# A change to a kernel

A Trainium2 kernel in Tile. Each change is traced through the code before it is run; then its result is given, and at the end why.

## The inputs

From the reference program:

~~~python
D_MODEL = 1024
BATCH = 1
SEQ = 512
DEPTH = 1
CTX_LEN = 256
GRID_W = 64
W_R = 1280
H_R = 5
BW = W_R // H_R
LRU_C = 8.0
CONV_R = 4
CONV_R_LEFT = 2
W_G = 1024
H_G = 8
GC = W_G // H_G
CHUNK = 128
D_FF = 2816
N_MOD = 6
EPS = 1e-6
OFF_RX = 0
OFF_RG = OFF_RX + W_R
OFF_U = OFF_RG + W_R
OFF_V = OFF_U + W_G
OFF_GR = OFF_V + W_G
OFF_GG = OFF_GR + D_MODEL
N_IN = OFF_GG + D_MODEL
kernel_name = "hybrid_rglru_gmlp_convffn_diffusion_block"
_first_inputs = setup_inputs
_narrow_inputs = setup_inputs
~~~

The reference program's inputs, by name, type and shape:

~~~text
x: float32 [1, 512, 1024]
c: float32 [1, 1024]
ctx: float32 [1, 256, 1024]
c_ctx: float32 [1024]
w_mod: float32 [1, 1024, 6144]
b_mod: float32 [1, 6144]
g_norm1: float32 [1, 1024]
w_in: float32 [1, 1024, 6656]
conv_w: float32 [1, 4, 1280]
conv_b: float32 [1, 1280]
lru_lam: float32 [1, 2, 1280]
lru_wa: float32 [1, 2, 5, 256, 256]
lru_ba: float32 [1, 2, 1280]
lru_wx: float32 [1, 2, 5, 256, 256]
lru_bx: float32 [1, 2, 1280]
g_v: float32 [1, 1024]
w_s: float32 [1, 8, 128, 128]
b_s: float32 [1, 128, 8]
w_pr: float32 [1, 1280, 1024]
w_pg: float32 [1, 1024, 1024]
w_out: float32 [1, 1024, 1024]
g_norm2: float32 [1, 1024]
w_up: float32 [1, 1024, 5632]
ffn_conv_w: float32 [1, 3, 3, 2816]
ffn_conv_b: float32 [1, 2816]
w_down: float32 [1, 2816, 1024]
g_final: float32 [1024]
~~~

## The kernel

This version passes the check below. Parts that the changes do not touch are left out, as marked.

~~~python
from contextlib import ExitStack
from itertools import count
import numpy as np
import concourse.bass as bass
import concourse.tile as tile
from concourse import mybir
from concourse.masks import make_identity
from concourse._compat import with_exitstack
F32 = mybir.dt.float32
F32R = mybir.dt.float32r
AF = mybir.ActivationFunctionType
ALU = mybir.AluOpType
PSUM = bass.MemoryType.PSUM
P = 128
D = 1024
T = 512
TC = 256
TT = T + TC
KD = D // P
W_R = 1280
NR = W_R // P
NH = 5
NG = 8
D_FF = 2816
NF = D_FF // P
GRID_W = 64
ROWS = T // GRID_W
EPS = 1e-6
BLK = 1024
NFIRST = 2
GR_AT = {4: (2, 3), 5: (4, 5, 6, 7)}
LEAD = 1
WARM = 24
CTX_AT = 3
STAGES = ((0, 12), (12, 22))
_cols = {}
_n = 0
for _name, _w in (
    ("bmod", 48), ("g1", 8), ("g2", 8), ("convw", 40), ("convb", 10),
    ("lam", 20), ("ba", 20), ("bx", 20), ("gv", 8), ("ffw", NF * 9), ("ffb", NF),
):
    _cols[_name] = _n
    _n += _w
NS = _n
class Weights:
    def __init__(self, tc, raw, hl, ahead):
        self.tc, nc = tc, tc.nc
        self.nc, self.raw, self.hl, self.ahead = nc, raw, hl, ahead
        self.boost = 0
        self.behind = self.last = None
        self.chain = None
        self.units = []
        self.blocks = []
        self.loaded = 0
        self.split = 0
        self.taken = 0
        self.tiles = {}
    def queued(self, dma):
        if self.chain is not None:
            if self.last is not None:
                self.chain(dma, self.last)
            self.last = dma
    def add(self, src, sizes, on_pool=False, extra=False):
        u = len(self.units)
        self.units.append((src, sum(sizes)))
        at = 0
        for n in sizes:
            self.blocks.append((u, at, n, on_pool, extra))
            at += n
    def load(self, u):
        while self.loaded <= u:
            src, n = self.units[self.loaded]
            t = self.raw.tile([P, 2 * BLK], F32, tag="raw", name=f"raw{self.loaded}")
            self.queued(self.nc.sync.dma_start(t[:, :n], src))
            self.tiles[self.loaded] = t
            self.loaded += 1
        return self.tiles[u]
    def prepare(self, upto):
        nc = self.nc
        while self.split <= min(upto, len(self.blocks) - 1):
            u, at, n, on_pool, extra = self.blocks[self.split]
            r = self.load(u)[:, at : at + n]
            hl = self.extra if extra else self.hl
            h = hl.tile([P, n], F32R, tag="wh", name=f"wh{self.split}")
            l = hl.tile([P, n], F32R, tag="wl", name=f"wl{self.split}")
            cast = nc.scalar.copy(h[:, :n], r)
            if self.behind is not None:
                self.behind(cast)
            eng = nc.gpsimd if on_pool else nc.vector
            eng.tensor_tensor(l[:, :n], r, h[:, :n].bitcast(F32), op=ALU.subtract)
            self.tiles["b", self.split] = (h, l)
            self.split += 1
    def take(self, ahead=None):
        i = self.taken
        self.taken += 1
        with self.tc.high_priority(offset=self.boost):
            self.prepare(i + (self.ahead if ahead is None else ahead))
        return self.tiles.pop(("b", i))
@with_exitstack
def hybrid_block(ctx: ExitStack, tc: tile.TileContext, a: dict, out: bass.AP):
    nc = tc.nc
    def pool(name, bufs=1, side="left"):
        return tc.tile_pool(name=name, bufs=bufs, side=side, reuse_waits="tile")
    def opened(name, bufs=1, side="left"):
        stack = ExitStack()
        return stack, stack.enter_context(pool(name, bufs, side))
# ... lines 107 to 109 left out
    ps = ctx.enter_context(tc.tile_pool(name="ps", bufs=6, space=PSUM))
    psx = ctx.enter_context(tc.tile_pool(name="psx", bufs=1, space=PSUM))
    auxs = count()
    def after(ins, other):
        tc.add_manual_dep(ins.ins, other.ins.name,
                          mybir.DependencyInfo(mybir.DependencyClass.NoSync, mybir.DependencyReason.DATA), reason="order")
        return ins
    def mm_tile(name):
        return ps.tile([P, T], F32, tag="mm", name=name)
    def aux_tile(name, slot=None):
        slot = next(auxs) % 2 if slot is None else slot
        return psx.tile([P, T], F32, tag=f"aux{slot}", name=name)
    def mm3(o, wh, wl, xh, xl, first, last):
        nc.tensor.matmul(o, wh, xh, start=first, stop=False)
        nc.tensor.matmul(o, wh, xl, start=False, stop=False)
        nc.tensor.matmul(o, wl, xh, start=False, stop=last)
    W = Weights(tc, wraw, whl, ahead=2)
    FW = (4 + NFIRST) * P
    for k in range(2):
        W.add(a["w_first"][0][:, k * FW : (k + 1) * FW], [FW], extra=True)
    for i in range(1, 4):
        W.add(a["w_first"][i], [FW] * 2, extra=True)
    def add_tiles(name, j, n=BLK, **kw):
        W.add(a[name][j], [n, n], **kw)
    for h in range(1, NH + 1):
# ... lines 135 to 143 left out
    for i in range(4):
        add_tiles("w_v", i)
    for i in range(5):
        add_tiles("w_pr", i)
    for jp in range(4):
        add_tiles("w_u", jp)
    for jp in range(4):
        add_tiles("w_gg", jp)
        add_tiles("w_pg", jp)
    for i in range(4):
        add_tiles("w_out", i)
    for i0, i1 in STAGES:
        for i in range(i0, i1):
            add_tiles("w_up", i, on_pool=i <= 1, extra=i == 0)
        for hf in range(2):
            for i in range(i0 // 2, i1 // 2):
                W.add(a["w_down"][hf, i], [BLK])
    sm = glob.tile([P, NS], F32, name="sm")
    def col(name, i, n=1):
        o = _cols[name] + i
        return sm[:, o : o + n]
    ident = glob.tile([P, P], F32, name="ident")
    make_identity(nc, ident)
    ones = glob.tile([P, P], F32, name="ones")
    nc.gpsimd.memset(ones, 1.0)
    cbx = glob.tile([P, D], F32, name="cbx")
    sc = glob.tile([P, KD], F32, name="sc")
    eps = glob.tile([P, 1], F32, name="eps")
    nc.gpsimd.memset(eps, EPS)
    inverse, roots = {}, {}
    def rstd_of(p, ss, tag, n=1, bias=None):
        r = p.tile([P, n], F32, tag=f"{tag}r", name=f"{tag}r", bufs=2)
        roots[tag] = nc.scalar.activation(r, ss, AF.Sqrt, scale=1.0 / D, bias=eps if bias is None else bias)
        inverse[tag] = nc.vector.reciprocal(r, r)
        return r
    def spread_rows(o, r, n):
        for t in range(n):
            mm = nc.tensor.matmul(o[:, t * P : (t + 1) * P], r[:, t : t + 1].to_broadcast([P, P]), ident,
                                  start=True, stop=True)
        return mm
    hxp, hx_pool = opened("hx")
    hxh = hx_pool.tile([P, KD, T], F32R, name="hxh")
    hxl = hx_pool.tile([P, KD, T], F32R, name="hxl")
    rxp, rx_pool = opened("rx", side="right")
    hch = rx_pool.tile([P, KD, TC], F32R, name="hch")
    hcl = rx_pool.tile([P, KD, TC], F32R, name="hcl")
    exp, W.extra = opened("whl1", bufs=KD, side="right")
    rx_ps, rg_ps = {}, {}
    with pool("pro", side="right") as pro:
        crow = pro.tile([2 * KD, P], F32, name="crow")
        W.chain = after
        W.queued(nc.sync.dma_start(crow, a["c_row"]))
        wms = {}
        def load_mod(k):
            wms[k] = pro.tile([P, 2, KD, P], F32, tag="wm", name=f"wm{k}", bufs=3)
            W.queued(nc.sync.dma_start(wms[k].rearrange("p s k c -> p (s k c)"), a["w_mod01"][k]))
        xin = pro.tile([P, KD, T], F32, name="xin")
        cin = pro.tile([P, KD, TC], F32, name="cin")
# ... lines 202 to 209 left out
        sig = pro.tile([2 * KD, P], F32, name="sig")
        nc.scalar.activation(sig, crow, AF.Sigmoid)
        rooted = nc.scalar.activation(pro.tile([2 * KD, 1], F32, name="root"), sig[:, 0:1], AF.Sqrt)
        nc.vector.tensor_tensor(sig, sig, crow, op=ALU.mult)
        c32 = pro.tile([P, KD, 32], F32, name="c32")
        nc.gpsimd.memset(c32, 0.0)
        warm = mm_tile("warm")
        ahead = None
        psc = mm_tile("psc")
        for n in range(WARM):
            if n == WARM // 4:
                ahead = after(nc.tensor.transpose(psc[:, : 2 * KD], sig, ident[: 2 * KD, : 2 * KD]), ahead)
            mm = nc.tensor.matmul(warm[:, :P], ident, ones, start=True, stop=True)
            ahead = after(mm, ahead) if ahead else mm
        nc.vector.tensor_copy(c32[:, :, 0:2], psc[:, : 2 * KD].rearrange("p (n k) -> p k n", n=2))
        copied = nc.vector.tensor_copy(sc, psc[:, :KD])
        sel = pro.tile([P, 2, 2], F32, name="sel")
        quarters = ident.rearrange("p (s h c) -> p s h c", s=2, h=2)
        nc.gpsimd.tensor_tensor(sel, quarters[:, :, 0, 0:2], quarters[:, :, 1, 0:2], op=ALU.add)
        bm1 = pro.tile([P, KD, 2], F32, name="bm1")
        mss = {}
        def mod_cols(k, behind):
            pm = aux_tile(f"pm{k}", 1)
            for kk in range(KD // 2):
                for s in range(2):
                    for h in range(2):
                        at = 64 * s + 32 * h
                        mm = nc.tensor.matmul(pm[at : at + 32, :P], c32[:, 4 * h + kk, :], wms[k][:, s, 4 * h + kk, :],
                                              start=kk == 0, stop=kk == KD // 2 - 1, tile_position=(0, at))
                        if kk == 0 and s == 0 and h == 0:
                            after(mm, behind)
            rows = pro.tile([P, P], F32, tag="mrow", name=f"mrow{k}", bufs=2)
            nc.scalar.copy(rows, pm[:, :P])
            nc.tensor.matmul(pm[:, P : P + 4], rows, sel.rearrange("p s n -> p (s n)"), start=True, stop=True)
            ms = mss[k] = pro.tile([P, 2, 2], F32, tag="ms", name=f"ms{k}", bufs=KD)
            nc.vector.tensor_tensor(ms, pm[:, P : P + 4].rearrange("p (s n) -> p n s", s=2),
                                    bm1[:, k].unsqueeze(1).to_broadcast([P, 2, 2]), op=ALU.add)
            nc.vector.tensor_scalar(ms[:, :, 1], ms[:, :, 1], col("g1", k), None, op0=ALU.mult)
        rb = pro.tile([P, TT], F32, name="rb")
        ones1 = ones[:, 0:1]
        def norm_sums(name, x, r0, n, gate=lambda ins, k: ins):
            sqs = pro.tile([P, r0], F32, name=f"sqs{name}")
            gate(nc.scalar.activation(sqs, x[:, 0, :], AF.Square), 0)
            for k in range(1, KD):
                q = pro.tile([P, T], F32, tag="sq", name=f"sq{name}{k}", bufs=3)[:, :r0]
                gate(nc.scalar.activation(q, x[:, k, :], AF.Square), k)
                add = nc.vector.tensor_tensor(sqs, sqs, q, op=ALU.add)
                if name == "x" and k == 1:
                    after(add, copied)
            pss = aux_tile(f"pss{name}", 0)
            for t in range(n):
                mm = nc.tensor.matmul(pss[:, t : t + 1], sqs[:, t * P : (t + 1) * P], ones1, start=True, stop=True)
            r = rstd_of(pro, pss[:, :n], f"n1{name}", n)
            prb = aux_tile(f"rb{name}", 0)[:, :r0]
            return prb, spread_rows(prb, r, n), mm
        prb, _, summed = norm_sums("x", xin, T, T // P, lambda ins, j: after(ins, rooted))
        hxs = [roots["n1x"]]
        W.behind = lambda cast: after(cast, hxs[-1])
        turned = inverse["n1x"]
        after(nc.vector.tensor_copy(bm1[:, :, 0], col("bmod", 0, KD)), turned)
        after(nc.vector.tensor_scalar(bm1[:, :, 1], col("bmod", KD, KD), 1.0, None, op0=ALU.add), turned)
        mod_cols(0, summed)
        gr_ps = {j: mm_tile(f"gr{j}") for j in range(NFIRST)}
        for j in range(2):
            rx_ps[j] = mm_tile(f"rx{j}")
            rg_ps[j] = mm_tile(f"rg{j}")
        starts = {}
        def products(k, wh, wl, outs):
            xs = ((hxh[:, k, :], hxl[:, k, :]), (hch[:, k, :], hcl[:, k, :]))
            for o, j, n in outs:
                c = slice(j * P, (j + 1) * P)
                for m, (w, x) in enumerate(((wh, xs[n][0]), (wh, xs[n][1]), (wl, xs[n][0]))):
                    first, last = k == 0 and m == 0, k == KD - 1 and m == 2
                    mm = nc.tensor.matmul(o, w[:, c], x, start=first and (n == 0 or j == 0), stop=last and (n == 0 or j == 1))
                    if (first or last) and n:
                        if j:
                            after(mm, shared)
                        shared = mm
                        if first and not j:
                            starts["c"] = mm
            return mm
        OUTS = [(rx_ps[j], j, 0) for j in range(2)] + [(rg_ps[j], 2 + j, 0) for j in range(2)]
        OUTS += [(gr_ps[j], 4 + j, 0) for j in range(NFIRST)]
        PARTS = ((xin, TC, TT, hxh, hxl), (cin, 0, TC, hch, hcl))
        def mod_h(k, n, spread=None):
            src, lo, hi, dh, dl = PARTS[n]
            x, sh = src[:, k, :], mss[k][:, n, 0:1]
            nc.vector.scalar_tensor_tensor(x, x, mss[k][:, n, 1:2], rb[:, lo:hi] if spread is None else spread,
                                           op0=ALU.mult, op1=ALU.mult)
            act = nc.scalar.activation(dh[:, k, :], x, AF.Identity, bias=sh)
            if n == 0:
                hxs.append(act)
            nc.vector.scalar_tensor_tensor(dl[:, k, :], x, sh, dh[:, k, :].bitcast(F32), op0=ALU.add, op1=ALU.subtract)
# ... lines 303 to 305 left out
        blks, ready = [], 0
        for k in range(KD):
# ... lines 308 to 317 left out
            if k == 0:
                W.queued(nc.sync.dma_start(cin.rearrange("p k t -> p (k t)"), a["ctx"]))
            mm = products(k, *blks[k], OUTS[:1])
            if k + 1 < KD:
                mod_cols(k + 1, mm)
                mod_h(k + 1, 0)
            last = products(k, *blks[k], OUTS[1:])
            if k == CTX_AT + 1:
                cprb, _, _ = norm_sums("c", cin, TC, TC // P, lambda ins, j: after(ins, hxs[CTX_AT + 1 + j // 4]))
                normed = nc.scalar.copy(rb[:, :TC], cprb)
            if k > CTX_AT + 1:
                for _ in range(3):
                    if ready < KD:
                        mod_h(ready, 1)
                        ready += 1
        rxc = aux_tile("rxc", 0)
        COUTS = [(rxc[:, j * TC : (j + 1) * TC], j, 1) for j in range(2)]
        for k in range(KD):
            products(k, *blks[k], COUTS)
        after(starts["c"], last)
        for j in range(2):
            rx_ps[j] = (rx_ps[j], COUTS[j][0])
        W.prepare(KD + 1)
        W.chain = W.behind = None
    exp.close()
    W.boost = 1000
    amp, am_pool = opened("am")
    am = am_pool.tile([P, KD, T], F32, name="am")
    for j, pg in gr_ps.items():
        gated = nc.scalar.activation(am[:, j, :], pg, AF.Sigmoid)
    with pool("cb") as cp:
        cs = cp.tile([P, D], F32, name="cs")
# ... lines 350 to 352 left out
    yr = yr_pool.tile([P, NR, T], F32, name="yr")
    def gemm(o, blk, xh, xl, nk=KD):
        wh, wl = blk
        for k in range(nk):
            c = slice(k * P, (k + 1) * P)
            mm3(o, wh[:, c], wl[:, c], xh[:, k, :], xl[:, k, :], k == 0, k == nk - 1)
    lam = col("lam", 0, 20)
    nsp8 = glob.tile([P, 20], F32, name="nsp8")
    sp4 = glob.tile([P, 20], F32, name="sp4")
    with pool("lamp") as lp:
        z = lp.tile([P, 20], F32, name="z")
        s = lp.tile([P, 20], F32, name="s")
        s2 = lp.tile([P, 20], F32, name="s2")
        q = lp.tile([P, 20], F32, name="q")
        after(nc.vector.scalar_tensor_tensor(z, lam, -1.0, lam, op0=ALU.mult, op1=ALU.max), inverse["n1c"])
        after(nc.scalar.activation(z, z, AF.Exp, scale=-1.0), gated)
# ... lines 369 to 380 left out
    lru = rxp.enter_context(pool("lru", side="right"))
    PADW = 2 + TC + 2 + T + 1
    CW = PADW - 3
    XO = TC + 2
    pads = []
    for i in range(2):
        t = lru.tile([P, PADW], F32, name=f"pad{i}")
# ... lines 388 to 392 left out
    def rx_head(h):
        if h > 0:
            for jj in range(2):
                j = 2 * h + jj
                blk = W.take()
                rx_ps[j] = (mm_tile(f"rx{j}"), mm_tile(f"rxc{j}")[:, :TC])
                gemm(rx_ps[j][0], blk, hxh, hxl)
                gemm(rx_ps[j][1], blk, hch, hcl)
        xr[h] = lru.tile([P, 2, TT], F32, tag="xr", name=f"xr{h}", bufs=2)
        xrh[h] = lru.tile([P, 2, TT], F32R, tag="xrh", name=f"xrh{h}")
        xrl[h] = lru.tile([P, 2, TT], F32R, tag="xrl", name=f"xrl{h}")
        for jj in range(2):
            j = 2 * h + jj
            px, pc = rx_ps.pop(j)
            pad = pads[jj]
            nc.scalar.copy(pad[:, 2 : 2 + TC], pc)
            nc.scalar.copy(pad[:, 4 + TC : 4 + TC + T], px)
            acc = lru.tile([P, CW], F32, tag="cacc", name=f"cacc{j}", bufs=1)
            nc.vector.tensor_scalar(acc, pad[:, 0:CW], col("convw", 4 * j), col("convb", j),
                                    op0=ALU.mult, op1=ALU.add)
            for k in (1, 2):
                nc.vector.scalar_tensor_tensor(acc, pad[:, k : k + CW], col("convw", 4 * j + k), acc,
                                               op0=ALU.mult, op1=ALU.add)
            for lo, n, at in ((0, TC, 0), (XO, T, TC)):
                nc.vector.scalar_tensor_tensor(xr[h][:, jj, at : at + n], pad[:, lo + 3 : lo + 3 + n],
                                               col("convw", 4 * j + 3), acc[:, lo : lo + n],
                                               op0=ALU.mult, op1=ALU.add)
            nc.scalar.copy(xrh[h][:, jj, :], xr[h][:, jj, :])
            nc.vector.tensor_tensor(xrl[h][:, jj, :], xr[h][:, jj, :], xrh[h][:, jj, :].bitcast(F32),
                                    op=ALU.subtract)
    def rg_head(h):
        for jj in range(2):
            j = 2 * h + jj
            if h > 0:
                rg_ps[j] = mm_tile(f"rg{j}")
                gemm(rg_ps[j], W.take(), hxh, hxl)
            rgs[j] = lru.tile([P, T], F32, tag="rg", name=f"rgs{j}", bufs=3)
            nc.scalar.activation(rgs[j], rg_ps.pop(j), AF.Gelu_apprx_tanh)
    def gates_head(h):
        r, i, av = {}, {}, {}
        for d in range(2):
            wh, wl = W.take()
            for jj in range(2):
# ... lines 436 to 438 left out
                r[u] = lru.tile([P, TT], F32, tag="r", name=f"r{h}{u}", bufs=4)
                i[u] = lru.tile([P, TT], F32, tag="i", name=f"i{h}{u}", bufs=4)
# ... lines 441 to 451 left out
        for u in range(4):
            ci = 10 * (u // 2) + 2 * h + u % 2
            av[u] = lru.tile([P, TT], F32, tag="a", name=f"a{h}{u}", bufs=4)
# ... lines 455 to 475 left out
    def merge_gate(j):
        pg = mm_tile(f"gr{j}")
        gemm(pg, W.take(), hxh, hxl)
        nc.scalar.activation(am[:, j, :], pg, AF.Sigmoid)
# ... lines 480 to 489 left out
    rxp.close()
    late = ctx.enter_context(pool("late", side="right"))
    m5 = late.tile([P, D], F32, name="m5")
    nc.gpsimd.dma_start(m5, a["rows"][0])
    mcol = late.tile([P, 3, KD], F32, name="mcol")
    vp, v_pool = opened("v", side="right")
    vg = v_pool.tile([P, 4, D], F32, name="vg")
    yhp, yh_pool = opened("yrhl", side="right")
    yrh = yh_pool.tile([P, NR, T], F32R, name="yrh")
    yrl = yh_pool.tile([P, NR, T], F32R, name="yrl")
    for hf in range(2):
        pv = [mm_tile(f"v{hf}{t}") for t in range(4)]
        for kb in range(4):
            wh, wl = W.take()
            for t in range(4):
                for q in range(2):
# ... lines 506 to 510 left out
    for j in range(0, NR, 2):
        nc.scalar.copy(yrh[:, j : j + 2, :], yr[:, j : j + 2, :])
        nc.vector.tensor_tensor(yrl[:, j : j + 2, :], yr[:, j : j + 2, :], yrh[:, j : j + 2, :].bitcast(F32),
                                op=ALU.subtract)
    yrp.close()
    mop, mo_pool = opened("mod")
    for t in range(4):
        junk = mo_pool.tile([P, D], F32, tag="junk", name=f"vj{t}")
        ss = mo_pool.tile([P, 1], F32, tag="vss", name=f"vss{t}", bufs=2)
        nc.scalar.activation(junk, vg[:, t, :], AF.Square, accum_out=ss)
        r = rstd_of(mo_pool, ss, "nv")
        nc.vector.tensor_scalar(vg[:, t, :], vg[:, t, :], r, None, op0=ALU.mult)
    macc = []
    def mod_step(n, k, p):
        wm = p.tile([P, D], F32, tag="wmod", name=f"wmod{n}{k}", bufs=2)
        nc.gpsimd.dma_start(wm, a["w_mod25"][n - 2, k])
        if n < 5:
            m = mcol[:, n - 2, k : k + 1]
            nc.vector.scalar_tensor_tensor(wm, wm, 1.0, cbx, op0=ALU.mult, op1=ALU.mult, accum_out=m)
            if k == KD - 1:
                m = mcol[:, n - 2, :]
                nc.vector.tensor_tensor(m, m, col("bmod", 8 * n, KD), op=ALU.add)
                if n == 4:
                    nc.vector.scalar_tensor_tensor(m, m, 1.0, col("g2", 0, KD), op0=ALU.add, op1=ALU.mult)
        elif k == 0:
            macc.append(late.tile([P, D], F32, name="macc"))
            nc.vector.tensor_scalar(macc[0], wm, sc[:, k : k + 1], None, op0=ALU.mult)
        else:
            nc.vector.scalar_tensor_tensor(macc[0], wm, sc[:, k : k + 1], macc[0], op0=ALU.mult, op1=ALU.add)
    def mod_rows5():
        for hf in range(2):
            c = slice(hf * T, (hf + 1) * T)
            pb = aux_tile(f"mb{hf}")
            nc.tensor.matmul(pb, ones, macc[0][:, c], start=True, stop=True)
            nc.vector.tensor_tensor(m5[:, c], m5[:, c], pb, op=ALU.add)
# ... lines 546 to 560 left out
    mgh = mg_pool.tile([P, KD, T], F32R, name="mgh")
    mgl = mg_pool.tile([P, KD, T], F32R, name="mgl")
    ygp, yg_pool = opened("yg", side="right")
    ygh = yg_pool.tile([P, KD, T], F32R, name="ygh")
    ygl = yg_pool.tile([P, KD, T], F32R, name="ygl")
    with pool("sp") as sp:
        wst = sp.tile([P, NG, P], F32, name="wst")
        nc.gpsimd.dma_start(wst, a["w_st"])
        bsb = sp.tile([P, NG, P], F32, name="bsb")
        nc.gpsimd.dma_start(bsb, a["b_sb"])
        for j in range(NG):
            pu = mm_tile(f"u{j}")
            gemm(pu, W.take(), hxh, hxl)
            ug = sp.tile([P, T], F32, tag="ug", name=f"ug{j}", bufs=2)
            nc.scalar.activation(ug, pu, AF.Gelu_apprx_tanh)
            pz = mm_tile(f"s{j}")
            for n in range(4):
                nc.tensor.matmul(pz[:, n * P : (n + 1) * P], vg[:, n, j * P : (j + 1) * P], wst[:, j, :],
                                 start=True, stop=True)
            s = sp.tile([P, 4, P], F32, tag="s", name=f"s{j}s", bufs=2)
            for n in range(4):
                nc.vector.scalar_tensor_tensor(s[:, n, :], pz[:, n * P : (n + 1) * P], col("gv", j), bsb[:, j, :],
                                               op0=ALU.mult, op1=ALU.add)
            nc.vector.tensor_tensor(ug, ug, s.rearrange("p n c -> p (n c)"), op=ALU.mult)
            nc.scalar.copy(ygh[:, j, :], ug)
            nc.vector.tensor_tensor(ygl[:, j, :], ug, ygh[:, j, :].bitcast(F32), op=ALU.subtract)
            mod_step(4, j, sp)
    with pool("gg") as gg:
        for jp in range(4):
            gr = {}
            for jj in range(2):
                j = 2 * jp + jj
                pg = mm_tile(f"gg{j}")
                gemm(pg, W.take(), hxh, hxl)
                gr[jj] = gg.tile([P, T], F32, tag="gate", name=f"gg{j}s", bufs=4)
                nc.scalar.activation(gr[jj], pg, AF.Sigmoid)
            for jj in range(2):
                j = 2 * jp + jj
                pp = mm_tile(f"pg{j}")
                gemm(pp, W.take(), ygh, ygl)
                nc.vector.tensor_tensor(gr[jj], pp, gr[jj], op=ALU.mult)
                nc.vector.tensor_tensor(gr[jj], gr[jj], am[:, j, :], op=ALU.add)
                nc.scalar.copy(mgh[:, j, :], gr[jj])
                nc.vector.tensor_tensor(mgl[:, j, :], gr[jj], mgh[:, j, :].bitcast(F32), op=ALU.subtract)
                mod_step(5, j, gg)
    ygp.close()
    amp.close()
    hxp.close()
    x1p = ctx.enter_context(pool("x1"))
    x1c = x1p.tile([P, KD, T], F32, name="x1c")
    for i in range(4):
        nc.gpsimd.dma_start(x1c[:, 2 * i : 2 * i + 2, :].rearrange("p k t -> p (k t)"), a["xc"][i])
    x1 = x1p.tile([P, 4, D], F32, name="x1")
    gfb = x1p.tile([P, D], F32, name="gfb")
    nc.gpsimd.dma_start(gfb, a["rows"][1])
    h2_pool = ctx.enter_context(pool("h2"))
    h2h = h2_pool.tile([P, KD, T], F32R, name="h2h")
    h2l = h2_pool.tile([P, KD, T], F32R, name="h2l")
    def gemm_part(o, blk, xh, xl, lo, hi, ks):
        wh, wl = blk
        for k in ks:
            c = slice(k * P, (k + 1) * P)
            mm3(o[:, lo:hi], wh[:, c], wl[:, c], xh[:, k, lo:hi], xl[:, k, lo:hi], k == 0, k == KD - 1)
    HALVES = ((0, T // 2), (T // 2, T))
    pu, blk = {}, {}
    exp, W.extra = opened("whl2", bufs=2, side="right")
    with pool("norm") as norm:
        nc.scalar.activation(norm.tile([P, 1], F32, name="warm"), ones[:, 0:1], AF.Sqrt)
        sqs = norm.tile([P, T], F32, name="sqs")
        def out_post(j, po, lo, hi):
            x = x1c[:, j, lo:hi]
            nc.vector.scalar_tensor_tensor(x, po[:, lo:hi], mcol[:, 0, j : j + 1], x, op0=ALU.mult, op1=ALU.add)
            if j == 0:
                nc.scalar.activation(sqs[:, lo:hi], x, AF.Square)
                return
            sq = norm.tile([P, T], F32, tag="sq", name=f"osq{j}{lo}", bufs=2)
            nc.scalar.activation(sq[:, lo:hi], x, AF.Square)
            nc.vector.tensor_tensor(sqs[:, lo:hi], sqs[:, lo:hi], sq[:, lo:hi], op=ALU.add)
        def norm2(lo, hi):
            n = (hi - lo) // P
            pss = aux_tile(f"qss{lo}")
            for t in range(n):
                nc.tensor.matmul(pss[:, t : t + 1], sqs[:, lo + t * P : lo + (t + 1) * P], ones[:, 0:1],
                                 start=True, stop=True)
            r = rstd_of(norm, pss[:, :n], "n2", n)
            prb = aux_tile(f"qrb{lo}")[:, : hi - lo]
            spread_rows(prb, r, n)
            rb = norm.tile([P, hi - lo], F32, tag="rb", name=f"rb2{lo}", bufs=2)
            nc.scalar.copy(rb, prb)
            for k in range(KD):
                h = norm.tile([P, hi - lo], F32, tag="h", name=f"h2{lo}{k}", bufs=4)
                sh = mcol[:, 1, k : k + 1]
                nc.vector.scalar_tensor_tensor(h, x1c[:, k, lo:hi], mcol[:, 2, k : k + 1], rb,
                                               op0=ALU.mult, op1=ALU.mult)
                nc.scalar.activation(h2h[:, k, lo:hi], h, AF.Identity, bias=sh)
                nc.vector.scalar_tensor_tensor(h2l[:, k, lo:hi], h, sh, h2h[:, k, lo:hi].bitcast(F32),
                                               op0=ALU.add, op1=ALU.subtract)
        SPLIT = 5
        for j in range(SPLIT):
            po = mm_tile(f"o{j}")
            gemm(po, W.take(), mgh, mgl)
            out_post(j, po, 0, T)
            if j == 1:
                mod_rows5()
        pos, blks = {}, {}
        for j in range(SPLIT, KD):
            pos[j] = mm_tile(f"o{j}")
            blks[j] = W.take()
        FIRST = ((0, 0), (0, 1), (1, 0), (1, 1))
        def out_half(lo, hi):
            for j in range(SPLIT, KD):
                gemm_part(pos[j], blks[j], mgh, mgl, lo, hi, range(KD))
                out_post(j, pos[j], lo, hi)
        def up_half(lo, hi, ks):
            for k in ks:
                for u in FIRST:
                    gemm_part(pu[u], blk[u], h2h, h2l, lo, hi, [k])
        out_half(*HALVES[0])
        norm2(*HALVES[0])
        out_half(*HALVES[1])
        for u in FIRST:
            pu[u] = mm_tile(f"up{u[0]}{u[1]}")
        for n, u in enumerate(FIRST):
            blk[u] = W.take(ahead=3 - n)
        up_half(*HALVES[0], range(KD // 2))
        norm2(*HALVES[1])
        up_half(*HALVES[0], range(KD // 2, KD))
        up_half(*HALVES[1], range(KD))
    exp.close()
    mgp.close()
    vp.close()
    def residual(t, hf, po, p, tag, lo=0, hi=T):
        c = slice(hf * T + lo, hf * T + hi)
        tmp = p.tile([P, T], F32, tag="res", name=f"res{tag}{t}{hf}{lo}", bufs=2)[:, lo:hi]
        nc.vector.tensor_tensor(tmp, po[:, : hi - lo], m5[:, c], op=ALU.mult)
        nc.vector.tensor_tensor(x1[:, t, c], x1[:, t, c], tmp, op=ALU.add)
    left = {}
    def sum_sq(t, c0, c1):
        junk = fw.tile([P, T], F32, tag="junk", name=f"fj{t}{c0}", bufs=2)
        ss = fw.tile([P, 1], F32, tag="ss", name=f"fss{t}{c0}", bufs=12)
        nc.scalar.activation(junk[:, : c1 - c0], x1[:, t, c0:c1], AF.Square, accum_out=ss)
        return ss
    def final_left(t):
        left[t] = sum_sq(t, 0, T)
        nc.vector.tensor_scalar(left[t], left[t], 1.0 / D, EPS, op0=ALU.mult, op1=ALU.add)
        nc.gpsimd.tensor_tensor(x1c[:, t, :], x1[:, t, :T], gfb[:, :T], op=ALU.mult)
    def final_right(t, cuts):
        sums = [sum_sq(t, T + lo, T + hi) for lo, hi in cuts]
        for x in sums[:-1]:
            nc.vector.scalar_tensor_tensor(left[t], x, 1.0 / D, left[t], op0=ALU.mult, op1=ALU.add)
        r = rstd_of(fw, sums[-1], "n3", bias=left[t])
        rows = out[t * P : (t + 1) * P]
        a0, a1 = x1c[:, t, :], x1[:, t, T:]
        nc.scalar.activation(a0, a0, AF.Copy, scale=r)
        nc.sync.dma_start(rows[:, :T], a0)
        nc.vector.scalar_tensor_tensor(a1, a1, r, gfb[:, T:], op0=ALU.mult, op1=ALU.mult)
        nc.sync.dma_start(rows[:, T:], a1)
    def token_major(t):
        for hf in range(2):
            tp = aux_tile(f"tq{t}{hf}")
            for q in range(4):
                nc.tensor.transpose(tp[:, q * P : (q + 1) * P], x1c[:, 4 * hf + q, t * P : (t + 1) * P], ident)
            nc.scalar.copy(x1[:, t, hf * T : (hf + 1) * T], tp)
    fp, f_pool = opened("f", side="right")
    fw = ctx.enter_context(pool("ffn"))
    fs = {}
    def up_post(i, pg, pv):
        g3 = pg.rearrange("p (r c) -> p r c", c=GRID_W)
        acc = fw.tile([P, ROWS, GRID_W], F32, tag="acc", name=f"acc{i}", bufs=2)
        nc.scalar.activation(acc, g3, AF.Identity, scale=col("ffw", 9 * i + 4), bias=col("ffb", i))
        for q in (0, 1, 2, 3, 5, 6, 7, 8):
            dy, dx = q // 3 - 1, q % 3 - 1
            r0, r1 = max(0, -dy), ROWS - max(0, dy)
            c0, c1 = max(0, -dx), GRID_W - max(0, dx)
            o = acc[:, r0:r1, c0:c1]
            nc.vector.scalar_tensor_tensor(o, g3[:, r0 + dy : r1 + dy, c0 + dx : c1 + dx], col("ffw", 9 * i + q), o,
                                           op0=ALU.mult, op1=ALU.add)
        accf = acc.rearrange("p r c -> p (r c)")
        nc.scalar.activation(accf, accf, AF.Gelu_apprx_tanh)
        f = fw.tile([P, T], F32, tag="f", name=f"f{i}", bufs=2)
        nc.vector.tensor_tensor(f, accf, pv, op=ALU.mult)
        fh = f_pool.tile([P, T], F32R, tag="fh", name=f"fh{i}", bufs=14)
        fl = f_pool.tile([P, T], F32R, tag="fl", name=f"fl{i}", bufs=14)
        nc.scalar.copy(fh, f)
        nc.vector.tensor_tensor(fl, f, fh.bitcast(F32), op=ALU.subtract)
        fs[i] = (fh, fl)
    def down_mm(o, t, blk, k0, nk, first, last, lo=0, hi=T):
        wh, wl = blk
        for q in range(nk):
            fh, fl = fs[k0 + q]
            xs, ws = slice(t * P, (t + 1) * P), slice(q * T + lo, q * T + hi)
            mm3(o[:, : hi - lo], fh[:, xs], fl[:, xs], wh[:, ws], wl[:, ws], first and q == 0, last and q == nk - 1)
# ... lines 753 to 788 left out
_SHAPES_OUT = (1, T, D)
# ... lines 790 to 805 left out
    wm = np.asarray(v["w_mod"][0])
# ... lines 807 to 809 left out
    def stat(w, nk):
        w = np.asarray(w)
        return w.reshape(nk, P, -1, P).transpose(2, 1, 0, 3)
    def pairs(w, nk=KD):
        s = stat(w, nk)
        return f(s.reshape(s.shape[0] // 2, 2, P, nk * P).transpose(0, 2, 1, 3).reshape(-1, P, 2 * nk * P))
    def mov(w):
        w = np.asarray(w).reshape(-1, 4, P, 2, T)
        return f(w.transpose(3, 0, 2, 1, 4).reshape(-1, P, 4 * T))
    wi = np.asarray(v["w_in"][0])
    orx, org, ou, ov, ogr, ogg = 0, W_R, 2 * W_R, 2 * W_R + D, 2 * W_R + 2 * D, 2 * W_R + 3 * D
    first = np.concatenate([wi[:, orx : orx + 256], wi[:, org : org + 256], wi[:, ogr : ogr + NFIRST * P]], axis=1)
# ... lines 822 to 829 left out
    lru = np.stack([np.asarray(v["lru_wa"][0]), np.asarray(v["lru_wx"][0])])
# ... lines 831 to 842 left out
def kernel(**inputs):
# ... lines 844 to 847 left out
    for name, arr in _layout(inputs).items():
        arrays[f"in_{name}"] = arr
        aps[name] = nc.dram_tensor(f"in_{name}", arr.shape, F32, kind="ExternalInput").ap()
    out = nc.dram_tensor("out_0", (T, D), F32, kind="ExternalOutput").ap()
# ... lines 852 to 856 left out
~~~

## The check

Each version is built for the chip and then run in the instruction-level simulator with its race detector on. The run must end, and the outputs must be finite and agree with the reference within bounds. A version can fail by a data race, a semaphore race, a deadlock, NaN or inf, wrong values, a read of memory that it has not written, or a refusal by the build. The simulator fills memory that was never written with NaN and refuses most reads of bytes that still belong to an earlier tile. Tile gives a tile its slot at its first write; tiles of one tag take their slots in the order in which the code first writes them, while other ready work may be reordered; a deadlock over slots is found when the kernel is built. The race detector takes semaphore waits and drains, with what follows from them, as order. Queue order serves between TensorE's matmuls and transposes, except in the row-tile case below; on another engine it does not order a compute instruction's write after an earlier compute instruction's read, whatever the distance. It also counts as data races, when nothing orders them, two engines on one PSUM bank and 32-partition quadrant, reads included; two matmuls from different row tiles of one tiling mode into one bank and quadrant; and two Pool instructions in which different Q7 cores both read or both write the same 16 partitions, the cores being counted from each operand's start partition. A wait on an engine's compute instruction covers its earlier compute instructions. Most reads of SBUF or PSUM bytes last written under another tensor's name are refused, padding included.

## Change 1, to the kernel above

~~~diff
--- before.py
+++ after.py
@@ -30,7 +30,7 @@
 NFIRST = 2
 GR_AT = {4: (2, 3), 5: (4, 5, 6, 7)}
 LEAD = 1
-WARM = 24
+WARM = 15
 CTX_AT = 3
 STAGES = ((0, 12), (12, 22))
 _cols = {}
@@ -81,8 +81,9 @@
             u, at, n, on_pool, extra = self.blocks[self.split]
             r = self.load(u)[:, at : at + n]
             hl = self.extra if extra else self.hl
-            h = hl.tile([P, n], F32R, tag="wh", name=f"wh{self.split}")
-            l = hl.tile([P, n], F32R, tag="wl", name=f"wl{self.split}")
+            w = n if extra else BLK
+            h = hl.tile([P, w], F32R, tag="wh", name=f"wh{self.split}")
+            l = hl.tile([P, w], F32R, tag="wl", name=f"wl{self.split}")
             cast = nc.scalar.copy(h[:, :n], r)
             if self.behind is not None:
                 self.behind(cast)
@@ -154,7 +155,7 @@
         add_tiles("w_out", i)
     for i0, i1 in STAGES:
         for i in range(i0, i1):
-            add_tiles("w_up", i, on_pool=i <= 1, extra=i == 0)
+            add_tiles("w_up", i, extra=i <= 1)
         for hf in range(2):
             for i in range(i0 // 2, i1 // 2):
                 W.add(a["w_down"][hf, i], [BLK])
@@ -214,61 +215,95 @@
         c32 = pro.tile([P, KD, 32], F32, name="c32")
         nc.gpsimd.memset(c32, 0.0)
         warm = mm_tile("warm")
-        ahead = None
+        line = []
+        def in_line(mm):
+            if line:
+                after(mm, line[-1])
+            line.append(mm)
+            return mm
+        def idle(n):
+            for _ in range(n):
+                in_line(nc.tensor.matmul(warm[:, :P], ident, ones, start=True, stop=True))
         psc = mm_tile("psc")
-        for n in range(WARM):
-            if n == WARM // 4:
-                ahead = after(nc.tensor.transpose(psc[:, : 2 * KD], sig, ident[: 2 * KD, : 2 * KD]), ahead)
-            mm = nc.tensor.matmul(warm[:, :P], ident, ones, start=True, stop=True)
-            ahead = after(mm, ahead) if ahead else mm
+        idle(WARM // 3)
+        in_line(nc.tensor.transpose(psc[:, : 2 * KD], sig, ident[: 2 * KD, : 2 * KD]))
+        idle(WARM - WARM // 3)
         nc.vector.tensor_copy(c32[:, :, 0:2], psc[:, : 2 * KD].rearrange("p (n k) -> p k n", n=2))
         copied = nc.vector.tensor_copy(sc, psc[:, :KD])
         sel = pro.tile([P, 2, 2], F32, name="sel")
         quarters = ident.rearrange("p (s h c) -> p s h c", s=2, h=2)
         nc.gpsimd.tensor_tensor(sel, quarters[:, :, 0, 0:2], quarters[:, :, 1, 0:2], op=ALU.add)
-        bm1 = pro.tile([P, KD, 2], F32, name="bm1")
+        bm1 = pro.tile([P, KD], F32, name="bm1")
         mss = {}
-        def mod_cols(k, behind):
+        def mod_strips(k, order):
             pm = aux_tile(f"pm{k}", 1)
             for kk in range(KD // 2):
                 for s in range(2):
                     for h in range(2):
                         at = 64 * s + 32 * h
-                        mm = nc.tensor.matmul(pm[at : at + 32, :P], c32[:, 4 * h + kk, :], wms[k][:, s, 4 * h + kk, :],
-                                              start=kk == 0, stop=kk == KD // 2 - 1, tile_position=(0, at))
-                        if kk == 0 and s == 0 and h == 0:
-                            after(mm, behind)
+                        order(nc.tensor.matmul(pm[at : at + 32, :P], c32[:, 4 * h + kk, :], wms[k][:, s, 4 * h + kk, :],
+                                               start=kk == 0, stop=kk == KD // 2 - 1, tile_position=(0, at)))
             rows = pro.tile([P, P], F32, tag="mrow", name=f"mrow{k}", bufs=2)
-            nc.scalar.copy(rows, pm[:, :P])
-            nc.tensor.matmul(pm[:, P : P + 4], rows, sel.rearrange("p s n -> p (s n)"), start=True, stop=True)
+            return pm, rows, nc.scalar.copy(rows, pm[:, :P])
+        def mod_turn(k, pm, rows):
+            mm = nc.tensor.matmul(pm[:, P : P + 4], rows, sel.rearrange("p s n -> p (s n)"), start=True, stop=True)
             ms = mss[k] = pro.tile([P, 2, 2], F32, tag="ms", name=f"ms{k}", bufs=KD)
-            nc.vector.tensor_tensor(ms, pm[:, P : P + 4].rearrange("p (s n) -> p n s", s=2),
-                                    bm1[:, k].unsqueeze(1).to_broadcast([P, 2, 2]), op=ALU.add)
-            nc.vector.tensor_scalar(ms[:, :, 1], ms[:, :, 1], col("g1", k), None, op0=ALU.mult)
+            nc.vector.tensor_scalar(ms[:, :, 1], pm[:, P + 2 : P + 4], bm1[:, k : k + 1], col("g1", k),
+                                    op0=ALU.add, op1=ALU.mult)
+            nc.vector.tensor_scalar(ms[:, :, 0], pm[:, P : P + 2], col("bmod", k), None, op0=ALU.add)
+            return mm
+        def mod_cols(k, behind):
+            first = []
+            def order(mm):
+                if not first:
+                    after(mm, behind)
+                first.append(mm)
+            mod_turn(k, *mod_strips(k, order)[:2])
         rb = pro.tile([P, TT], F32, name="rb")
         ones1 = ones[:, 0:1]
-        def norm_sums(name, x, r0, n, gate=lambda ins, k: ins):
+        def norm_sums(name, x, r0, n):
             sqs = pro.tile([P, r0], F32, name=f"sqs{name}")
-            gate(nc.scalar.activation(sqs, x[:, 0, :], AF.Square), 0)
+            gate = lambda k: hxs[CTX_AT + 1 + k // 4]
+            after(nc.scalar.activation(sqs, x[:, 0, :], AF.Square), gate(0))
             for k in range(1, KD):
-                q = pro.tile([P, T], F32, tag="sq", name=f"sq{name}{k}", bufs=3)[:, :r0]
-                gate(nc.scalar.activation(q, x[:, k, :], AF.Square), k)
-                add = nc.vector.tensor_tensor(sqs, sqs, q, op=ALU.add)
-                if name == "x" and k == 1:
-                    after(add, copied)
+                q = pro.tile([P, T], F32, tag="sq", name=f"sq{name}{k}", bufs=5)[:, :r0]
+                after(nc.scalar.activation(q, x[:, k, :], AF.Square), gate(k))
+                nc.vector.tensor_tensor(sqs, sqs, q, op=ALU.add)
             pss = aux_tile(f"pss{name}", 0)
             for t in range(n):
-                mm = nc.tensor.matmul(pss[:, t : t + 1], sqs[:, t * P : (t + 1) * P], ones1, start=True, stop=True)
+                nc.tensor.matmul(pss[:, t : t + 1], sqs[:, t * P : (t + 1) * P], ones1, start=True, stop=True)
             r = rstd_of(pro, pss[:, :n], f"n1{name}", n)
             prb = aux_tile(f"rb{name}", 0)[:, :r0]
-            return prb, spread_rows(prb, r, n), mm
-        prb, _, summed = norm_sums("x", xin, T, T // P, lambda ins, j: after(ins, rooted))
-        hxs = [roots["n1x"]]
+            spread_rows(prb, r, n)
+            return prb
+        sqs = {k: pro.tile([P, T], F32, tag="sqx", name=f"sqx{k}", bufs=KD) for k in range(KD)}
+        for k in range(KD - 1):
+            after(nc.scalar.activation(sqs[k], xin[:, k, :], AF.Square), rooted)
+        for k in range(1, 4):
+            add = nc.vector.tensor_tensor(sqs[0], sqs[0], sqs[k], op=ALU.add)
+            if k == 1:
+                after(add, copied)
+        add = after(nc.vector.tensor_tensor(sqs[7], xin[:, 7, :], xin[:, 7, :], op=ALU.mult), add)
+        nc.vector.tensor_tensor(sqs[6], sqs[6], sqs[7], op=ALU.add)
+        pss = aux_tile("pssx", 0)
+        for k in (0, 4, 5, 6):
+            for t in range(4):
+                in_line(nc.tensor.matmul(pss[:, t : t + 1], sqs[k][:, t * P : (t + 1) * P], ones1,
+                                         start=k == 0 and t == 0, stop=k == 6 and t == 3))
+            if k != 6:
+                idle(1)
+        r = rstd_of(pro, pss[:, :4], "n1x", 4)
+        pm, rows, turn = mod_strips(0, in_line)
+        prb = aux_tile("rbx", 0)
+        for t in range(4):
+            in_line(nc.tensor.matmul(prb[:, t * P : (t + 1) * P], r[:, t : t + 1].to_broadcast([P, P]), ident,
+                                     start=True, stop=True))
+            if t == 1:
+                in_line(mod_turn(0, pm, rows))
+        idle(6)
+        hxs = [turn]
         W.behind = lambda cast: after(cast, hxs[-1])
-        turned = inverse["n1x"]
-        after(nc.vector.tensor_copy(bm1[:, :, 0], col("bmod", 0, KD)), turned)
-        after(nc.vector.tensor_scalar(bm1[:, :, 1], col("bmod", KD, KD), 1.0, None, op0=ALU.add), turned)
-        mod_cols(0, summed)
+        after(nc.vector.tensor_scalar(bm1, col("bmod", KD, KD), 1.0, None, op0=ALU.add), add)
         gr_ps = {j: mm_tile(f"gr{j}") for j in range(NFIRST)}
         for j in range(2):
             rx_ps[j] = mm_tile(f"rx{j}")
@@ -281,6 +316,8 @@
                 for m, (w, x) in enumerate(((wh, xs[n][0]), (wh, xs[n][1]), (wl, xs[n][0]))):
                     first, last = k == 0 and m == 0, k == KD - 1 and m == 2
                     mm = nc.tensor.matmul(o, w[:, c], x, start=first and (n == 0 or j == 0), stop=last and (n == 0 or j == 1))
+                    if first and not n:
+                        after(mm, line[-1])
                     if (first or last) and n:
                         if j:
                             after(mm, shared)
@@ -323,7 +360,7 @@
                 mod_h(k + 1, 0)
             last = products(k, *blks[k], OUTS[1:])
             if k == CTX_AT + 1:
-                cprb, _, _ = norm_sums("c", cin, TC, TC // P, lambda ins, j: after(ins, hxs[CTX_AT + 1 + j // 4]))
+                cprb = norm_sums("c", cin, TC, TC // P)
                 normed = nc.scalar.copy(rb[:, :TC], cprb)
             if k > CTX_AT + 1:
                 for _ in range(3):
@@ -407,7 +444,7 @@
             pad = pads[jj]
             nc.scalar.copy(pad[:, 2 : 2 + TC], pc)
             nc.scalar.copy(pad[:, 4 + TC : 4 + TC + T], px)
-            acc = lru.tile([P, CW], F32, tag="cacc", name=f"cacc{j}", bufs=1)
+            acc = lru.tile([P, 896], F32, tag="cacc", name=f"cacc{j}", bufs=1)[:, :CW]
             nc.vector.tensor_scalar(acc, pad[:, 0:CW], col("convw", 4 * j), col("convb", j),
                                     op0=ALU.mult, op1=ALU.add)
             for k in (1, 2):
@@ -491,7 +528,7 @@
     late = ctx.enter_context(pool("late", side="right"))
     m5 = late.tile([P, D], F32, name="m5")
     nc.gpsimd.dma_start(m5, a["rows"][0])
-    mcol = late.tile([P, 3, KD], F32, name="mcol")
+    mcol = late.tile([P, P // KD, KD], F32, name="mcol")
     vp, v_pool = opened("v", side="right")
     vg = v_pool.tile([P, 4, D], F32, name="vg")
     yhp, yh_pool = opened("yrhl", side="right")
@@ -521,8 +558,8 @@
         r = rstd_of(mo_pool, ss, "nv")
         nc.vector.tensor_scalar(vg[:, t, :], vg[:, t, :], r, None, op0=ALU.mult)
     macc = []
-    def mod_step(n, k, p):
-        wm = p.tile([P, D], F32, tag="wmod", name=f"wmod{n}{k}", bufs=2)
+    def mod_step(n, k, p, bufs=2):
+        wm = p.tile([P, D], F32, tag="wmod", name=f"wmod{n}{k}", bufs=bufs)
         nc.gpsimd.dma_start(wm, a["w_mod25"][n - 2, k])
         if n < 5:
             m = mcol[:, n - 2, k : k + 1]
@@ -578,13 +615,11 @@
                 nc.tensor.matmul(pz[:, n * P : (n + 1) * P], vg[:, n, j * P : (j + 1) * P], wst[:, j, :],
                                  start=True, stop=True)
             s = sp.tile([P, 4, P], F32, tag="s", name=f"s{j}s", bufs=2)
-            for n in range(4):
-                nc.vector.scalar_tensor_tensor(s[:, n, :], pz[:, n * P : (n + 1) * P], col("gv", j), bsb[:, j, :],
-                                               op0=ALU.mult, op1=ALU.add)
+            nc.vector.scalar_tensor_tensor(s, pz.rearrange("p (n c) -> p n c", n=4), col("gv", j),
+                                           bsb[:, j].unsqueeze(1).to_broadcast([P, 4, P]), op0=ALU.mult, op1=ALU.add)
             nc.vector.tensor_tensor(ug, ug, s.rearrange("p n c -> p (n c)"), op=ALU.mult)
             nc.scalar.copy(ygh[:, j, :], ug)
             nc.vector.tensor_tensor(ygl[:, j, :], ug, ygh[:, j, :].bitcast(F32), op=ALU.subtract)
-            mod_step(4, j, sp)
     with pool("gg") as gg:
         for jp in range(4):
             gr = {}
@@ -602,7 +637,8 @@
                 nc.vector.tensor_tensor(gr[jj], gr[jj], am[:, j, :], op=ALU.add)
                 nc.scalar.copy(mgh[:, j, :], gr[jj])
                 nc.vector.tensor_tensor(mgl[:, j, :], gr[jj], mgh[:, j, :].bitcast(F32), op=ALU.subtract)
-                mod_step(5, j, gg)
+                mod_step(4, j, gg, 3)
+                mod_step(5, j, gg, 3)
     ygp.close()
     amp.close()
     hxp.close()
@@ -610,7 +646,6 @@
     x1c = x1p.tile([P, KD, T], F32, name="x1c")
     for i in range(4):
         nc.gpsimd.dma_start(x1c[:, 2 * i : 2 * i + 2, :].rearrange("p k t -> p (k t)"), a["xc"][i])
-    x1 = x1p.tile([P, 4, D], F32, name="x1")
     gfb = x1p.tile([P, D], F32, name="gfb")
     nc.gpsimd.dma_start(gfb, a["rows"][1])
     h2_pool = ctx.enter_context(pool("h2"))
@@ -623,7 +658,7 @@
             mm3(o[:, lo:hi], wh[:, c], wl[:, c], xh[:, k, lo:hi], xl[:, k, lo:hi], k == 0, k == KD - 1)
     HALVES = ((0, T // 2), (T // 2, T))
     pu, blk = {}, {}
-    exp, W.extra = opened("whl2", bufs=2, side="right")
+    exp, W.extra = opened("whl2", bufs=4, side="right")
     with pool("norm") as norm:
         nc.scalar.activation(norm.tile([P, 1], F32, name="warm"), ones[:, 0:1], AF.Sqrt)
         sqs = norm.tile([P, T], F32, name="sqs")
@@ -636,7 +671,7 @@
             sq = norm.tile([P, T], F32, tag="sq", name=f"osq{j}{lo}", bufs=2)
             nc.scalar.activation(sq[:, lo:hi], x, AF.Square)
             nc.vector.tensor_tensor(sqs[:, lo:hi], sqs[:, lo:hi], sq[:, lo:hi], op=ALU.add)
-        def norm2(lo, hi):
+        def sums2(lo, hi):
             n = (hi - lo) // P
             pss = aux_tile(f"qss{lo}")
             for t in range(n):
@@ -647,12 +682,16 @@
             spread_rows(prb, r, n)
             rb = norm.tile([P, hi - lo], F32, tag="rb", name=f"rb2{lo}", bufs=2)
             nc.scalar.copy(rb, prb)
+            return rb
+        def norm2(rb, lo, hi):
             for k in range(KD):
                 h = norm.tile([P, hi - lo], F32, tag="h", name=f"h2{lo}{k}", bufs=4)
                 sh = mcol[:, 1, k : k + 1]
                 nc.vector.scalar_tensor_tensor(h, x1c[:, k, lo:hi], mcol[:, 2, k : k + 1], rb,
                                                op0=ALU.mult, op1=ALU.mult)
-                nc.scalar.activation(h2h[:, k, lo:hi], h, AF.Identity, bias=sh)
+                turned = nc.scalar.activation(h2h[:, k, lo:hi], h, AF.Identity, bias=sh)
+                if lo and k == KD // 2:
+                    W.behind = lambda cast: after(cast, turned)
                 nc.vector.scalar_tensor_tensor(h2l[:, k, lo:hi], h, sh, h2h[:, k, lo:hi].bitcast(F32),
                                                op0=ALU.add, op1=ALU.subtract)
         SPLIT = 5
@@ -665,7 +704,7 @@
         pos, blks = {}, {}
         for j in range(SPLIT, KD):
             pos[j] = mm_tile(f"o{j}")
-            blks[j] = W.take()
+            blks[j] = W.take(ahead=2 + j - SPLIT)
         FIRST = ((0, 0), (0, 1), (1, 0), (1, 1))
         def out_half(lo, hi):
             for j in range(SPLIT, KD):
@@ -676,15 +715,17 @@
                 for u in FIRST:
                     gemm_part(pu[u], blk[u], h2h, h2l, lo, hi, [k])
         out_half(*HALVES[0])
-        norm2(*HALVES[0])
+        rb = sums2(*HALVES[0])
         out_half(*HALVES[1])
+        norm2(rb, *HALVES[0])
         for u in FIRST:
             pu[u] = mm_tile(f"up{u[0]}{u[1]}")
         for n, u in enumerate(FIRST):
             blk[u] = W.take(ahead=3 - n)
-        up_half(*HALVES[0], range(KD // 2))
-        norm2(*HALVES[1])
-        up_half(*HALVES[0], range(KD // 2, KD))
+        up_half(*HALVES[0], range(3))
+        rb = sums2(*HALVES[1])
+        up_half(*HALVES[0], range(3, KD))
+        norm2(rb, *HALVES[1])
         up_half(*HALVES[1], range(KD))
     exp.close()
     mgp.close()
@@ -723,6 +764,7 @@
             nc.scalar.copy(x1[:, t, hf * T : (hf + 1) * T], tp)
     fp, f_pool = opened("f", side="right")
     fw = ctx.enter_context(pool("ffn"))
+    x1 = fw.tile([P, 4, D], F32, name="x1")
     fs = {}
     def up_post(i, pg, pv):
         g3 = pg.rearrange("p (r c) -> p r c", c=GRID_W)
~~~

### Trace

1. The diff in order.
 - `WARM` goes from 24 to 15.
 - `prepare` allocates `wh`/`wl` with width `w`: `n` for extra blocks, else BLK.
 - `w_up` blocks with i<=1 all go to `W.extra`, split on Vector.
 - The warm-up becomes `line`/`in_line`/`idle` on the PSUM tile `warm`.
 - `bm1` shrinks to [P, KD]; `mod_cols` is split into `mod_strips` (aux1) and `mod_turn`.
 - `norm_sums` now serves only the context, with `sq` at bufs=5. The x sums use a new tag `sqx`, [P, T], bufs=KD, and accumulate in `pssx` (aux0), then `rbx` (aux0).
 - `products` gains an edge to `line[-1]`.
 - `cacc` becomes 896 wide and `mcol` [P, 16, 8].
 - `mod_step` takes a bufs argument, and step 4 moves into `gg`.
 - The four `s` instructions become one.
 - `whl2` goes from 2 to 4 bufs, and `x1` moves from `x1p` to `fw`.
 - `norm2` splits into `sums2`/`norm2`; the calls and `take(ahead=...)` change.

2. Does the single start flag in `pssx` damage sums? `start=k == 0 and t == 0` clears the bank's bits over all four quadrants. Columns 1 to 3 at k=0 find clear bits and overwrite, then k=4, 5, 6 add. The Trainium skill (PSUM) gives this idiom for disjoint columns. `in_line` fixes issue order on TensorE. The sum is complete: slot 0 collects 0 to 3, slots 4 and 5 stand alone, slot 6 collects 6 and 7. Square covers `range(KD - 1)` and Vector writes `sqs[7]`. This closes.

3. Can the warm-up line lock up? The mm tag has six slots. First writes run `warm`, `psc`, then `rx0, rx1, rg0, rg1, gr0, gr1`. The fifth and sixth of those need `psc` (read by the two copies) and `warm` released. `warm` ends with `idle(6)`, which stands before every first product through `after(mm, line[-1])`. Nothing in the line needs a product. `rbx` waits for the Sqrt that reads `pssx`; `mod_turn(0, ...)` waits for `rows`, copied from strips that precede it. No cycle appears.

4. Are the `mod_turn` operands legal and equal in value? Before, ms[:, :, 1] = (pm + 1 + bmod)·g1. Now `pm[:, P + 2 : P + 4]` plus `bm1[:, k : k + 1]` times `col("g1", k)` gives the same, since `sel` orders columns as (s n) and s=1 is P+2, P+3. Each instruction has one PSUM tensor input and fp32 pointer scalars. `bm1` is declared before and written after the first `mod_turn` reads it in code order: `mod_turn(0, pm, rows)` stands above `after(nc.vector.tensor_scalar(bm1, col("bmod", KD, KD), ...), add)`. This is a real question, because dependencies are recorded in traced order.

5. Following step 4: in trace order the read of `bm1[:, 0:1]` by `mod_turn(0)` comes first, and the only write comes below it. No earlier write of `bm1` is printed: the old `tensor_copy` and `tensor_scalar` writes are removed, and the hunk's lines between the declaration and the read are all shown. Tile therefore has no RAW edge; it would see a read of a tile without a slot and then a WAR edge that puts the write after the read. The manual edge ties the write only after `add`, not before the read. On this trace, column 0 is read before it is written. For k=1 to 7 the reads come after the write.

6. What does the builder do with that read? A tile gets its slot at its first write, so the read at `mod_turn(0)` names a tile with no slot. Whether that is refused at build or left to the simulator is unseen builder behaviour. If it builds, `bm1[:, 0:1]` holds either NaN filling or an earlier tile's bytes, and the simulator would stop the run. The old code had the same pair of writes traced above `mod_cols(0, summed)`, so the change moved the read above the write.

7. Space in `pro` also needs a sum, since `sqx` adds 8 × 2048 = 16384 bytes.
 - glob: sm 1600, ident and ones 1024, cbx 4096, small tiles about 256, so 6976.
 - hx 32768; hch and hcl 16384; whl1 8 × 2 × 3072 = 49152.
 - `pro`: wm 24576, xin 16384, cin 8192, sqx 16384, sq 10240, rb 3072, sqsc 1024, crow and sig 1024, c32 1024, mrow 1024, small about 480, so 83424.
 - Sum: 188704.
 The bufs of `wraw` and `whl` are left out. `out_half` holds `blks[5..7]` across both halves, all in `whl`, so `whl` has at least 3 × 8192 = 24576; `wraw` has at least 8192. The total is at least 221472.

8. The Trainium skill (SBUF) gives about 208 KiB usable, 212992 bytes. The new total is over by at least 8480. The old `pro` was 16384 + 4096 − 2048 − 32 = 18400 smaller, so at least 203072, or 211264 with two raw buffers, both of which fit. The move of `x1` (16384) alongside two more `whl2` pairs (16384) shows the later phase is also run near that limit. The pools `hx`, `rx`, `whl1`, `pro`, `whl` and `wraw` are all open together, so none can share bytes.

9. The remaining places.
 - `whl2` with 4 bufs holds exactly the four blocks of `w_up` 0 and 1; `take(ahead=4)` at j=7 reaches block 11 of that run, the fourth.
 - `mcol` columns 0 to 2 are the only ones used.
 - Step 4 in `gg` writes `mcol[:, 2]` before `norm2` reads it.
 - `x1` in `fw` is first written by `token_major`'s copy, whose calls are left out.
 - `s` reads one PSUM tensor and one SBUF broadcast of matching [P, 4, P] shape.
 - `norm2(rb, *HALVES[0])` reads `x1c` after `out_half`; `rb` has two bufs. These close.

10. Two faults stand. The SBUF total is met while pools are placed, before any instruction runs, and it rests on a lower bound for the left-out bufs. The early read of `bm1` is met later, in the simulator, unless the builder itself rejects a read of a tile without a slot, which is again a build refusal. The forecast is a refusal by the build, with a read of unwritten memory as the alternative.

Verdict before the run: the build refuses it (chance of passing: 4 in 100).

### Result

The version was refused by the build.

~~~text
ValueError: Not enough space for pool "pro" with 81.46875 kb per partition, max_allocated=0 in MemoryType.SB. There was 65 kb per partition left
  Pool allocated at kernel.py:193
  line 895, in kernel: hybrid_block(tc, aps, out)
~~~

## Trying a fix

Step 7's 83424 bytes for `pro` are the message's 81.46875 kb; 65 kb is 66560, so 16864 must go. `sqx` and `sq` never need separate slots: one four-slot tag saves 18432. Step 5's `bm1` write must also move above its first read.

~~~diff
--- before.py
+++ after.py
@@ -267,5 +267,5 @@
             after(nc.scalar.activation(sqs, x[:, 0, :], AF.Square), gate(0))
             for k in range(1, KD):
-                q = pro.tile([P, T], F32, tag="sq", name=f"sq{name}{k}", bufs=5)[:, :r0]
+                q = pro.tile([P, T], F32, tag="sqx", name=f"sq{name}{k}", bufs=4)[:, :r0]
                 after(nc.scalar.activation(q, x[:, k, :], AF.Square), gate(k))
                 nc.vector.tensor_tensor(sqs, sqs, q, op=ALU.add)
@@ -277,5 +277,5 @@
             spread_rows(prb, r, n)
             return prb
-        sqs = {k: pro.tile([P, T], F32, tag="sqx", name=f"sqx{k}", bufs=KD) for k in range(KD)}
+        sqs = {k: pro.tile([P, T], F32, tag="sqx", name=f"sqx{k}", bufs=4) for k in range(KD)}
         for k in range(KD - 1):
             after(nc.scalar.activation(sqs[k], xin[:, k, :], AF.Square), rooted)
@@ -286,4 +286,5 @@
         add = after(nc.vector.tensor_tensor(sqs[7], xin[:, 7, :], xin[:, 7, :], op=ALU.mult), add)
         nc.vector.tensor_tensor(sqs[6], sqs[6], sqs[7], op=ALU.add)
+        after(nc.vector.tensor_scalar(bm1, col("bmod", KD, KD), 1.0, None, op0=ALU.add), add)
         pss = aux_tile("pssx", 0)
         for k in (0, 4, 5, 6):
@@ -304,5 +305,4 @@
         hxs = [turn]
         W.behind = lambda cast: after(cast, hxs[-1])
-        after(nc.vector.tensor_scalar(bm1, col("bmod", KD, KD), 1.0, None, op0=ALU.add), add)
         gr_ps = {j: mm_tile(f"gr{j}") for j in range(NFIRST)}
         for j in range(2):
~~~

`pro` falls to 64992 bytes, 1568 below the room left. Four slots cannot lock up: tiles 1 to 3 are released by the adds, tile 0 by its matmuls, which need nothing from 4 to 7. `bm1` is now written before `mod_turn(0, ...)` reads it. The remaining risk is a later pool, where the wider `cacc` and `mcol` need space that rests on left-out lines, so a pass is likely but not sure. Chance of passing: 66 in 100.

The patched version passed the check.

The pass confirms that `pro` fits and that later pools took the wider `cacc` and `mcol`; the patched version was not run on a chip. The patch cures the shortage. It gives up separate slots: later `sqx` squares wait for released ones, and the context's five `sq` buffers become four. The moved `bm1` write was not tested alone.

## Why change 1 failed

A tag takes `bufs` slots of its largest tile, and pools that are open together must fit together; the code and the message give this rule. The passing kernel kept three `sq` slots and one `sqsx` tile, so its `pro` took 65024 bytes and left 1536 to spare. The change added 18400. The build refuses this version, so no program exists and nothing reaches a chip.

The trace in hindsight. Steps 7 and 8 decided it. The sum for `pro` in step 7 matches the message exactly, so the left-out lines inside that pool add no space. The overrun of "at least 8480" was a lower bound, because the `wraw` and `whl` bufs are left out.

One figure in step 7 is slightly low: `_n` sums to 402 columns, so `sm` takes at least 1608 bytes, not 1600. The total stays a lower bound and the verdict is unchanged. Step 6 rested on unseen builder behaviour, and step 9 on left-out `token_major` calls.

The second fault, the read of `bm1` in `mod_turn(0, pm, rows)` ahead of its only printed write, was never reached, since the build stopped first. The patched version does not have it: the write now stands before `pss = aux_tile("pssx", 0)`. How that read would have failed stays open.

To carry over. When a change adds a tag, a buffer or a wider tile to a pool, multiply bufs by the bytes of the largest tile for every tag of that pool and add the pools open beside it, before checking order. When a block moves, check that the write of each tile still precedes its first read in code order.
